# A change to a kernel

A Trainium2 kernel in raw Bass. Each change is traced through the code before it is run; then its result is given, and at the end why.

## The inputs

From the reference program:

~~~python
D_MODEL = 2048
BATCH = 1
SEQ = 256
DEPTH = 1
DEC_BATCH = 8
DEC_SEQ = 1
PAST_LEN = 256
PAGE_SIZE = 128
N_META = 16
SB_HEADS = 16
SB_HEAD_DIM = 64
D_ATTN = SB_HEADS * SB_HEAD_DIM
SB_SCALE = SB_HEAD_DIM ** -0.5
SB_BIAS_INIT = -7.0
Q_BLOCK = 128
D_CONV = D_MODEL // 2
CONV_WIDTH = 31
PEER_HEADS = 8
PEER_N_KEYS = 128
PEER_N_EXPERTS = PEER_N_KEYS * PEER_N_KEYS
PEER_QUERY_DIM = 256
PEER_HALF = PEER_QUERY_DIM // 2
PEER_TOPK = 16
PEER_TOKEN_CHUNK = 128
IN_COLS = 3 * D_ATTN + 2 * D_CONV + 2 * D_MODEL
SPLITS = (D_ATTN, 2 * D_ATTN, 3 * D_ATTN, 3 * D_ATTN + 2 * D_CONV, 3 * D_ATTN + 2 * D_CONV + D_MODEL)
RMS_EPS = 1e-6
LN_EPS = 1e-5
kernel_name = "hybrid_stickbreak_conformer_peer_step"
_drawn_inputs = setup_inputs
def setup_inputs(seed: int = 0) -> dict:
    key = jax.random.key(seed)
    ks = jax.random.split(key, 24)
    n_pages = PAST_LEN // PAGE_SIZE
    n_used = DEC_BATCH * n_pages
    n_pool = n_used + (n_used + 3) // 4
    f32 = jnp.float32
    def nrm(k, shape, scale):
        return jax.random.normal(k, shape, f32) * scale
    page_table = jax.random.permutation(ks[0], n_pool)[:n_used].reshape(DEC_BATCH, n_pages).astype(jnp.int32)
    return {
        'x_prompt': nrm(ks[1], (BATCH, SEQ, D_MODEL), 1.0),
        'x_sample': nrm(ks[2], (DEC_BATCH, DEC_SEQ, D_MODEL), 1.0),
        'cache_k': nrm(ks[3], (DEPTH, n_pool, PAGE_SIZE, SB_HEADS, SB_HEAD_DIM), 1.0),
        'cache_v': nrm(ks[4], (DEPTH, n_pool, PAGE_SIZE, SB_HEADS, SB_HEAD_DIM), 1.0),
        'state_conv': nrm(ks[5], (DEPTH, DEC_BATCH, CONV_WIDTH - 1, D_CONV), 0.5),
        'page_table': page_table,
        'meta_tokens': nrm(ks[6], (N_META, D_MODEL), 1.0),
        'norm_mix_g': 1.0 + nrm(ks[7], (DEPTH, D_MODEL), 0.02),
        'w_in': nrm(ks[8], (DEPTH, D_MODEL, IN_COLS), D_MODEL ** -0.5),
        'sb_bias': SB_BIAS_INIT + nrm(ks[22], (DEPTH, SB_HEADS), 0.1),
        'w_dw': nrm(ks[9], (DEPTH, CONV_WIDTH, D_CONV), CONV_WIDTH ** -0.5),
        'b_dw': nrm(ks[10], (DEPTH, D_CONV), 0.02),
        'conv_ln_g': 1.0 + nrm(ks[11], (DEPTH, D_CONV), 0.02),
        'conv_ln_b': nrm(ks[12], (DEPTH, D_CONV), 0.02),
        'w_branch_attn': nrm(ks[13], (DEPTH, D_ATTN, D_MODEL), D_ATTN ** -0.5),
        'w_branch_conv': nrm(ks[14], (DEPTH, D_CONV, D_MODEL), D_CONV ** -0.5),
        'w_out': nrm(ks[15], (DEPTH, D_MODEL, D_MODEL), D_MODEL ** -0.5),
        'norm_ffn_g': 1.0 + nrm(ks[16], (DEPTH, D_MODEL), 0.02),
        'w_query': nrm(ks[17], (DEPTH, D_MODEL, PEER_HEADS * PEER_QUERY_DIM), D_MODEL ** -0.5),
        'sub_keys': nrm(ks[18], (DEPTH, 2, PEER_N_KEYS, PEER_HALF), PEER_HALF ** -0.5),
        'expert_u': nrm(ks[19], (DEPTH, PEER_N_EXPERTS, D_MODEL), D_MODEL ** -0.5),
        'expert_v': nrm(ks[20], (DEPTH, PEER_N_EXPERTS, D_MODEL), 0.5 * PEER_HEADS ** -0.5),
        'norm_final_g': 1.0 + nrm(ks[21], (D_MODEL,), 0.02),
    }
def setup_inputs(seed=0):
    import zlib
    import numpy as np
    out = dict(_drawn_inputs(seed))
    spreads = {}
    factors = {'cache_k': 3.058,
     'cache_v': 2.873,
     'sb_bias': 8.0,
     'b_dw': 3.749,
     'conv_ln_g': 4.952,
     'conv_ln_b': 5.439,
     'w_branch_attn': 2.854,
     'norm_ffn_g': 4.301,
     'norm_final_g': 2.759}
    for name, (base, spread) in spreads.items():
        noise = np.random.default_rng([zlib.crc32(name.encode()), seed]).standard_normal(out[name].shape)
        drawn = base * np.exp(spread * noise) if base else spread * noise
        out[name] = __import__('jax').numpy.asarray(drawn.astype(out[name].dtype))
    for name, factor in factors.items():
        out[name] = (out[name] * factor).astype(out[name].dtype)
    return out
~~~

## The kernel

This version passes the check below. Parts that the changes do not touch are left out, as marked.

~~~python
from contextlib import ExitStack
import concourse.bass as bass
from concourse import mybir
F32 = mybir.dt.float32
F32R = mybir.dt.float32r
U32 = mybir.dt.uint32
I32 = mybir.dt.int32
ACT = mybir.ActivationFunctionType
ALU = mybir.AluOpType
AX_X = mybir.AxisListType.X
P = 128
D = 2048
# ... lines 13 to 24 left out
NK = 128
RMS_EPS, LN_EPS = 1e-6, 1e-5
HALF = 8
QT = HALF // 2
RAW, SPLIT = 4, 4
# ... lines 30 to 35 left out
PAIR_QRY = PAIR_OUT + T_QRY // 2
PAIR_U = PAIR_QRY + NK // 2
# ... lines 38 to 40 left out
GROUPS = (16, 32)
TG = sum(GROUPS)
TD = LIVE - TG
TT, RT = 3, 2
# ... lines 45 to 54 left out
def program(nc, ctx, weights, xT, gains, u_tiles, expert_v, v_rows, cache_k, cache_v, stateT, page_table, sb_bias,
# ... lines 56 to 90 left out
    gch = place("gch", at["sums"], [P, 3, TG])
    gw = place("gw", at["gch"], [P, TG])
    gu = place("gu", at["gw"], [P, TG])
# ... lines 94 to 169 left out
    gacc = place("gacc", at["wld"], [P, len(GROUPS), HALF * P])
# ... lines 171 to 201 left out
    gidx = place("gidx", at["chosen"], [P, 3, TG], I32)
# ... lines 203 to 210 left out
    gat = [place(f"gat{b}", at["fin_r"] + 4096 * b, [P, HALF * P]) for b in range(2)]
# ... lines 212 to 221 left out
    def sem(name):
        return ctx.enter_context(nc.semaphore(name))
    raw_in = [[sem(f"raw_in{s}_{r}") for r in range(2)] for s in range(RAW)]
    hi_done, lo_done, mm_done = sem("hi_done"), sem("lo_done"), sem("mm_done")
    tile_free = [sem("tile_free0"), sem("tile_free1")]
# ... lines 227 to 243 left out
    def split_hi(act, q0, k):
        act.wait_ge(raw_in[k // 2 % RAW][k % 2], 2 * q0 + 16 * (k // (2 * RAW)) + 16)
        act.wait_ge(mm_done, q0 + k + 1)
        nc.scalar.copy(hi[k % SPLIT][:], raw_quarter(k)).then_inc(hi_done, 1)
    def split_lo(dve, q0, k):
        dve.wait_ge(hi_done, q0 + k + 2 * RAW + 1)
        dve.wait_ge(mm_done, q0 + k + 1)
        nc.vector.tensor_tensor(lo[k % SPLIT][:], raw_quarter(k), hi[k % SPLIT][:].bitcast(F32),
                                ALU.subtract).then_inc(lo_done, 1)
    def tile_done(eng, i, b):
        eng.wait_ge(mm_done, 8 * i + 4 * b + 4 + SPLIT)
    def quarter_products(pe, q0, k, out, rhs, first, n, start, stop):
# ... lines 256 to 264 left out
        m.then_inc(mm_done, 1)
# ... lines 266 to 269 left out
    def pe_pairs(pe, first, last, rhs, n):
        with pe.Fori(first, last) as i:
            for b in range(2):
                pe.wait_ge(tile_free[b], i + 1)
# ... lines 274 to 297 left out
    def act_root(act, rt, nth, dim, e, n, at_bank=7):
        act.wait_ge(sum_ready, nth)
        nc.scalar.activation(rt[:, 0:n], ps[:, at_bank, 0:n], ACT.Abs_reciprocal_sqrt, bias=eps[:, e:e + 1],
                             scale=1.0 / dim).then_inc(root_ready, 1)
    def dve_rstd(dve, n, rt, rs, tp, nth, dim, e, at_bank=7):
        dve.wait_ge(root_ready, nth)
# ... lines 304 to 312 left out
    def norm_scaled(src, slots, s, j, g, rs, n):
        nc.vector.scalar_tensor_tensor(out=slots[:, s, 0:n], in0=src[:, j, 0:n],
                                       scalar=gain[:, g, j:j + 1] if isinstance(j, int) else gain[:, g, bass.ds(j, 1)],
                                       in1=rs[:, 0:n], op0=ALU.mult, op1=ALU.mult).then_inc(norm_ready, 1)
# ... lines 317 to 355 left out
        return NORM_AT.index(step) if step in NORM_AT else None
# ... lines 357 to 386 left out
    ZCOLS = [slice(0, (ZW + ZM) // 2), slice((ZW + ZM) // 2, ZW + ZM)]
# ... lines 388 to 400 left out
    with nc.Block() as block:
        @block.sync
        def _(sp):
# ... lines 404 to 421 left out
            for b in range(2):
                sp.wait_ge(tile_free[b], PAIR_V + 1)
# ... lines 424 to 433 left out
        def _(pool):
            pool.sem_inc(tile_free[0], 1)
            pool.sem_inc(tile_free[1], 1)
# ... lines 437 to 461 left out
            pool.wait_ge(tile_free[0], PAIR_Q + 1)
            pool.wait_ge(tile_free[1], PAIR_Q + 1)
            def page(n):
                cache = cache_k if n < NP else cache_v
                nc.gpsimd.indirect_dma_start(
                    ring[:, n % 4, :], None, cache,
                    bass.IndirectOffsetOnAxis(ap=rows[:, n % NP:n % NP + 1], axis=0)).then_inc(page_in[n % 4], 16)
# ... lines 469 to 499 left out
            pool.wait_ge(tile_free[0], PAIR_V + 1)
            pool.wait_ge(tile_free[1], PAIR_V + 1)
# ... lines 502 to 519 left out
        def _(act):
# ... lines 521 to 533 left out
            def copy_out(b):
                def f(i):
                    nc.scalar.copy(qkv[:, 2 * i + b, :], ps[:, b, 0:NT]).then_inc(tile_free[b], 1)
                return f
            def glu_gate(i):
                act.wait_ge(glu_done, i - PAIR_V + 1)
                nc.scalar.activation(sg[:], ps[:, 0, 0:NT], ACT.Sigmoid).then_inc(tile_free[0], 1)
            def gate_out(i, b):
                nc.scalar.copy(gates[:, 2 * (i - PAIR_GLU) + b, :], ps[:, b, 0:LIVE]).then_inc(tile_free[b], 1)
# ... lines 543 to 669 left out
        def _(pe):
            pe.sem_inc(o_done, 1)
            pe.sem_inc(mm_done, SPLIT)
# ... lines 673 to 687 left out
            pe.wait_ge(tile_free[0], PAIR_Q + 1)
            pe_tile_follow(pe, PAIR_Q, 0, h, NT, norm_lo, 0)
            pe.wait_ge(tile_free[1], PAIR_Q + 1)
# ... lines 691 to 696 left out
            def gate_tile(t):
                pe.wait_ge(tile_free[t % 2], PAIR_GLU + t // 2 + 1)
# ... lines 699 to 729 left out
            def suffix_sums(g):
                parts = sp_hi, sp_lo
                pe.wait_ge(sp_parts, 3 * (g + 1))
                for b in range(2):
                    o = ps[:, 2 + b, :]
                    last = o.rearrange("p (i c) -> p i c", i=2)[:, :, P:256]
# ... lines 736 to 789 left out
            for i in range(PAIR_V, PAIR_GLU):
                for b in range(2):
                    pe.wait_ge(tile_free[b], i + 1)
# ... lines 793 to 817 left out
        def _(dve):
# ... lines 819 to 830 left out
            def q_out(t):
                tile_done(dve, t // 2, t % 2)
                bank = t if t < 4 else t % 2
                nc.vector.scalar_tensor_tensor(out=qkv[:, t, 0:LIVE], in0=ps[:, bank, 0:LIVE], scalar=HD ** -0.5,
                                               in1=rstd[:, 0:LIVE], op0=ALU.mult, op1=ALU.mult)\
                    .then_inc(tile_free[t % 2], 1)
# ... lines 837 to 842 left out
            for k in range(4):
                split_lo(dve, 0, AHEAD + k)
                j = KD - 4 + k
                nc.vector.tensor_tensor(sqs[:, j, :], x[:, j, :], x[:, j, :], ALU.mult).then_inc(x_sq_dve, 1)
# ... lines 847 to 902 left out
            def page_heads(S):
                dve.wait_ge(page_used, NP + 8 * S + 8)
                nc.vector.tensor_tensor(vm[S][:].rearrange("p (h d) -> p h d", h=HEADS),
                                        ps[:, 2 + 2 * S:4 + 2 * S, :].rearrange("p a (h d) -> p (a h) d", d=HD),
                                        spread(mk16[:], 2, HD), ALU.mult).then_inc(vm_ready, 1)
            def glu_out(c):
                i = PAIR_V + c
                tile_done(dve, i, 1)
                dve.wait_ge(tile_free[0], i + 2)
# ... lines 912 to 919 left out
                dve.sem_inc(tile_free[1], 1)
            def first_tap(c):
                nc.vector.tensor_scalar(yc[:, c, 0:SEQ], cv[:, c, META:META + SEQ], dw[:, c, 0:1],
                                        cvec[:, 0, c:c + 1], ALU.mult, ALU.add).then_inc(tap_done, 1)
# ... lines 924 to 936 left out
            for i in range(PAIR_K, PAIR_GLU):
                b = i - PAIR_K
                for k in range(8):
# ... lines 940 to 942 left out
                    last = 2 * b + k // 4 - 1
# ... lines 944 to 1013 left out
            def softplus(g, part_of):
                dve.wait_ge(ln_done, g + 1)
                cols = ZCOLS[part_of]
                nc.vector.scalar_tensor_tensor(out=e[:, cols], in0=z[:, cols], scalar=0.0, in1=e[:, cols], op0=ALU.max,
                                               op1=ALU.add).then_inc(sp_ready, 1)
            def softplus_lo(g, part_of):
                dve.wait_ge(sp_parts, 3 * g + 1)
                cols = ZCOLS[part_of]
# ... lines 1022 to 1144 left out
    def mid_scalar(act):
        def sigmoid(q):
            t = slice(SIG * q, SIG * (q + 1))
            nc.scalar.activation(gates[:, t, :], gates[:, t, :], ACT.Sigmoid).then_inc(sig_done, 1)
        sigmoid(0)
        for m in range(32):
# ... lines 1151 to 1168 left out
            if m in (23, 25):
                js = slice(KC // 2 * ((m - 23) // 2), KC // 2 * ((m - 23) // 2 + 1))
                act.wait_ge(silu_done, KC)
                nc.scalar.copy(cv_p[0][:, js], yc[:, js]).then_inc(cv_hi, 1)
        with act.Fori(PAIR_CV, PAIR_BR) as i:
            for b in range(2):
# ... lines 1175 to 1177 left out
                nc.scalar.copy(mx[0][:, bass.ds(2 * n, 2), :], gates[:, bass.ds(2 * n, 2), :]).then_inc(mx_hi, 1)
        with act.Fori(PAIR_BR, PAIR_OUT) as i:
            for b in range(2):
# ... lines 1181 to 1184 left out
                nc.scalar.activation(raw2[0][:, t, :], x[:, t, 0:LIVE], ACT.Copy, scale=gain[:, 1, bass.ds(t, 1)])\
# ... lines 1186 to 1197 left out
        with act.Fori(PAIR_OUT + 1, PAIR_QRY) as i:
# ... lines 1199 to 1204 left out
    def mid_tensor(pe):
# ... lines 1206 to 1209 left out
        for n in range(8):
            i, b = PAIR_IN + n // 2, n % 2
            pe.wait_ge(tile_free[b], i + 1)
# ... lines 1213 to 1222 left out
        with pe.Fori(PAIR_CV, PAIR_BR) as i:
            for b in range(2):
                pe.wait_ge(tile_free[b], i + 1)
                branch_tile(i, b, cv_p)
        pe.wait_ge(tile_free[0], PAIR_BR + 1)
        pe_tile_follow(pe, PAIR_BR, 0, mx, LIVE, mx_lo, 0)
        pe.wait_ge(tile_free[1], PAIR_BR + 1)
        pe_tile(pe, PAIR_BR, 1, mx, LIVE)
        pe_pairs(pe, PAIR_BR + 1, PAIR_OUT, mx, LIVE)
        def scores(i, b):
            pe.wait_ge(tile_free[b], i + 2)
# ... lines 1234 to 1239 left out
        pe.wait_ge(tile_free[0], PAIR_OUT + 1)
        pe_tile_follow(pe, PAIR_OUT, 0, raw2, LIVE, raw2_lo, 0)
        pe_sum(pe, acc2, CALL[2], KD, LIVE)
        def query_tile(i, b, at=3):
            pe.wait_ge(tile_free[b], i + 1)
# ... lines 1245 to 1250 left out
        with pe.Fori(PAIR_OUT + 1, PAIR_QRY) as i:
# ... lines 1252 to 1254 left out
        pe.wait_ge(tile_free[0], PAIR_QRY + 1)
# ... lines 1256 to 1260 left out
        for q in range(2):
            m = pe.matmul(ps[0:PH * DEC, 4, NK * q:NK * q + NK], qdec[:, q].rearrange("p h t -> p (h t)"),
                          skT[:, q, :], start=True, stop=True)
        m.then_inc(dec_scored, 1)
    def mid_vector(dve):
        for m in range(32):
# ... lines 1267 to 1270 left out
            if 4 <= m < 8:
                for j in (2 * (m - 4), 2 * (m - 4) + 1):
                    nc.vector.scalar_tensor_tensor(out=yc[:, j, :], in0=ps[:, 6, 0:LIVE], scalar=-1.0 / DC,
                                                   in1=yc[:, j, :], op0=ALU.mult, op1=ALU.add)\
# ... lines 1275 to 1277 left out
            if 14 <= m < 18:
                for j in (2 * (m - 14), 2 * (m - 14) + 1):
                    nc.vector.tensor_tensor(yc[:, j, :], yc[:, j, :], rstd2[:], ALU.mult).then_inc(nrm_done, 1)
            if m in (24, 26):
                js = slice(KC // 2 * ((m - 24) // 2), KC // 2 * ((m - 24) // 2 + 1))
# ... lines 1283 to 1285 left out
            if m % 4 == 3:
# ... lines 1287 to 1289 left out
                nc.vector.tensor_tensor(gates[:, 2 * n:2 * n + 2, :], gates[:, 2 * n:2 * n + 2, :],
                                        ps[:, 2 * b:2 * b + 2, 0:LIVE], ALU.mult).then_inc(tile_free[b], 1)
        dve.wait_ge(sig_done, 2 * KD // SIG)
        dve.wait_ge(tile_free[0], PAIR_CV + 1)
        dve.wait_ge(tile_free[1], PAIR_CV + 1)
        with dve.Fori(PAIR_CV, PAIR_BR) as i:
            for b in range(2):
# ... lines 1297 to 1299 left out
                nc.vector.tensor_tensor(t2[:], gates[:, bass.ds(2 * n + KD, 2), :], ps[:, 2 * b:2 * b + 2, 0:LIVE],
                                        ALU.mult).then_inc(t1_done, 1)
                dve.wait_ge(t1_done, n + 1)
                nc.vector.tensor_tensor(gates[:, bass.ds(2 * n, 2), :], gates[:, bass.ds(2 * n, 2), :], t2[:],
                                        ALU.add).then_inc(mixed_done, 1)
                dve.sem_inc(tile_free[b], 1)
                dve.wait_ge(mx_hi, n + 1)
                nc.vector.tensor_tensor(mx[1][:, bass.ds(2 * n, 2), :], gates[:, bass.ds(2 * n, 2), :],
                                        mx[0][:, bass.ds(2 * n, 2), :].bitcast(F32), ALU.subtract)\
                    .then_inc(mx_lo, 2)
        dve.wait_ge(x_back, 16)
        with dve.Fori(PAIR_BR, PAIR_OUT) as i:
            for b in range(2):
# ... lines 1313 to 1318 left out
                dve.sem_inc(tile_free[b], 1)
                dve.wait_ge(raw2_hi, t + 1)
                dve.sem_inc(dve_go, 1)
                nc.vector.scalar_tensor_tensor(out=raw2[1][:, t, :], in0=x[:, t, 0:LIVE],
                                               scalar=gain[:, 1, bass.ds(t, 1)],
                                               in1=raw2[0][:, t, :].bitcast(F32), op0=ALU.mult,
                                               op1=ALU.subtract).then_inc(raw2_lo, 1)
        dve.sem_inc(sc_done, 2)
        def query_out(i, b):
            tile_done(dve, i, b)
            head = i - PAIR_OUT if isinstance(i, int) else bass.ds(i - PAIR_OUT, 1)
            nc.vector.tensor_tensor(qdec[:, b, head, :], ps[:, b, SEQ:LIVE],
                                    rstd2[:, SEQ:LIVE] if isinstance(i, int) else rstd2[:, SEQ:LIVE].unsqueeze(1),
                                    ALU.mult).then_inc(dec_query, 1)
            nc.vector.tensor_tensor(qry[:, b, 0:SEQ], ps[:, b, 0:SEQ], rstd2[:, 0:SEQ], ALU.mult)\
                .then_inc(tile_free[b], 1)
# ... lines 1335 to 1351 left out
        with dve.Fori(PAIR_OUT + 1, PAIR_QRY) as i:
# ... lines 1353 to 1362 left out
                keep_scores(j - 1, 1 - b)
                query_out(i, b)
        split_lo(dve, 8 * PAIR_QRY, AHEAD)
        keep_scores(2 * (PAIR_QRY - PAIR_OUT) - 1, 1)
    route, route_seen = sem("route"), sem("route_seen")
    u_out, w_in, w_mul = [sem("u_out0"), sem("u_out1")], [sem(f"w_in{h}") for h in range(3)], sem("w_mul")
    soft, soft_act, widx_made = sem("soft"), sem("soft_act"), sem("widx_made")
    w_added = [sem("w_added0"), sem("w_added1")]
    cell_step, poff_made = sem("cell_step"), sem("poff_made")
# ... lines 1372 to 1378 stand in the diff
    fin_sq, fin_gain, half_total = sem("fin_sq"), sem("fin_gain"), sem("half_total")
    PAIR_H = PAIR_QRY + DEC_PAIRS
    PAIR_R = PAIR_H + PH * HEAD_SPLITS // 8
    BATCH = 1
    BATCHES = PH // BATCH
    PAIR_S = [PAIR_H + HEAD_SPLITS * BATCH * (b + 1) // 8 for b in range(BATCHES)]
    SOFT = 5
    CELLS = 16 * PH * PK
    CHUNKS = NK // 4
    PAIR_W = PAIR_U - 10
    UP_CHUNKS = 3 * (PAIR_U - 1 - PAIR_W) + 1
    DROWS = PH * DEC
    rows_zero = sem("rows_zero")
    SEL = 16 * (2 + 2 * PH)
# ... lines 1393 to 1442 stand in the diff
                        half(p, i, k)
                    elif k == 6:
                        half(p, i, k, 1)
            after_pass(p)
    def chunk(i, k):
        n = 8 * i + k
        return bass.ds(n % NK if isinstance(i, int) else n, 2)
    def experts_sync(sp):
        def spill(i, b):
            sp.wait_ge(tile_free[b], i + 2)
            sp.dma_start(u_dram[2 * (i - PAIR_QRY) + b], ust[b][:]).then_inc(u_out[b], 16)
        def cells_in(m, h):
            sp.dma_start(wld[:, h], w_dram[bass.ds(4 * m, 4)].rearrange("n p t -> p n t")).then_inc(w_in[h], 16)
        def u_tiles_in(first, last):
            with sp.Fori(first, last) as i:
# ... lines 1458 to 1469 left out
        sp.dma_start(g_dram[0:TG - DEC, 0:2], gsel[P - TG + DEC:P, :, 0]).then_inc(sel_out, 16)
        sp.dma_start(g_dram[0:TG - DEC, 2], chosen[P - TG + DEC:P, 2, 1].rearrange("p h k -> p (h k)")).then_inc(sel_out, 16)
        for hd in range(PH):
            at_h, at_k = slice(DEC * hd, DEC * hd + DEC), slice(PK * hd, PK * hd + PK)
            sp.dma_start(g_dram[TG - DEC:TG, 0:2, at_k], gsel[at_h, :, 1, 0:PK]).then_inc(sel_out, 16)
            sp.dma_start(g_dram[TG - DEC:TG, 2, at_k], chosen[at_h, 2, 2, 0]).then_inc(sel_out, 16)
        u_tiles_in(PAIR_R + 2, PAIR_R + 5)
        sp.wait_ge(sel_out, SEL)
        for g, n in enumerate(GROUPS):
            rows_of = slice(G_FIRST[g], G_FIRST[g] + n)
            for r in range(P // n):
                sp.dma_start(gch[n * r:n * r + n, :, rows_of], g_dram[rows_of, :, n * r:n * r + n]).then_inc(sel_in, 16)
# ... lines 1482 to 1484 left out
        with sp.Fori(PAIR_W, PAIR_U - 1) as i:
# ... lines 1486 to 1494 left out
        for s in range(RAW):
            load_half(sp, 4 * (PAIR_U - 1) + s, s, u_tiles[4 * (PAIR_U - 1 - PAIR_QRY) + s])
            if s == 1:
                spill(PAIR_U - 3, 1)
                sp.wait_ge(w_mul, UP_CHUNKS)
                cells_in(UP_CHUNKS - 1, 0)
            if s == 3:
                spill(PAIR_U - 2, 0)
        for s in range(RAW):
            load_half(sp, C0 + s, s, expert_v[0, s])
            if s == 1:
                spill(PAIR_U - 2, 1)
            if s == 3:
                spill(PAIR_U - 1, 0)
        sp.wait_ge(w_mul, UP_CHUNKS + 1)
        cells_in(UP_CHUNKS, 1)
        def stream(first, last):
            with sp.Fori(first, last) as i:
                for s in range(RAW):
                    load_half(sp, C0 + 4 * i + s, s, expert_v[0, 4 * i + s])
        load_half(sp, C0 + RAW, 0, expert_v[0, RAW])
        spill(PAIR_U - 1, 1)
        for s in range(1, RAW):
            load_half(sp, C0 + RAW + s, s, expert_v[0, RAW + s])
        sp.wait_ge(w_mul, UP_CHUNKS + 4)
        cells_in(UP_CHUNKS + 1, 1)
# ... lines 1521 to 1523 left out
        for first, last in ((1, CHUNKS - UP_CHUNKS - 1), (CHUNKS - UP_CHUNKS - 1, NK // 8 - 1)):
            with sp.Fori(first, last) as i:
                for h in range(2):
                    for s in range(RAW):
                        load_half(sp, C0 + 8 * i + 4 * h + 4 + s, s, expert_v[0, 8 * i + 4 * h + 4 + s])
                        if first == 1 and h == 1 and s == 0:
                            sp.wait_ge(w_mul, UP_CHUNKS + i + 4)
                            cells_in(UP_CHUNKS + i + 1, 1)
                sp.dma_start(x2[:, bass.ds(i, 1)], x2_dram[:, bass.ds(i, 1)]).then_inc(x2_in, 16)
        stream(NK // 4 - 1, NK // 4)
        with sp.Fori(0, NK // 4) as i:
            for s in range(RAW):
                load_half(sp, C0 + NK + 4 * i + s, s, expert_v[1, 4 * i + s])
# ... lines 1537 to 1540 left out
    def experts_gpsimd(pool):
        pool.wait_ge(w_zeroed, 16 * NK // ZERO_N)
        nc.gpsimd.memset(chosen[:, :, 2], 0.0).then_inc(rows_zero, 1)
        nc.gpsimd.memset(gacc[:], 0.0).then_inc(gacc_zero, 1)
        pool.sem_inc(gat_used, 1)
        for b in range(2):
            pool.sem_inc(u_out[b], 1)
        def add_cells(hd, t, k):
            n = P if t == 0 else TD - P
            nc.gpsimd.indirect_dma_start(w_cells, bass.IndirectOffsetOnAxis(ap=widx[0:n, t, hd, k:k + 1], axis=0),
                                         chosen[0:n, 2, t, hd, k:k + 1], None, compute_op=ALU.add)\
                .then_inc(w_added[t], 16)
        for hd in range(PH):
            if hd % BATCH == 0:
                pool.wait_ge(soft, SOFT * (hd // BATCH + 1))
                pool.wait_ge(widx_made, RT * (hd // BATCH + 1))
            for t in range(RT):
                if hd:
                    pool.wait_ge(w_added[t], 16 * PK * hd)
                for k in range(PK):
# ... lines 1561 to 1584 stand in the diff
            if n == TG + 2:
                pool.wait_ge(mm_done, 2 * C0 + 2 * NK + SPLIT)
                nc.gpsimd.memset(gacc[:], 0.0).then_inc(gacc_zero, 1)
    def experts_scalar(act):
        def gelu(i, b):
            n = 2 * (i - PAIR_QRY) + b
            nc.scalar.activation(W[:, bass.ds(n, 1), :], ps[:, b:b + 1, 0:TD], ACT.Gelu_apprx_tanh)
            act.wait_ge(u_out[b], 16 * (i - PAIR_QRY) + 1)
            act.sem_inc(act_go, 1)
            nc.scalar.activation(ust[b][:], ps[:, b, TD:LIVE], ACT.Gelu_apprx_tanh).then_inc(tile_free[b], 1)
        def w_part(c, p, i, k):
            if p == 0:
                act.wait_ge(w_mul, CHUNKS + 3 if isinstance(i, int) and i else UP_CHUNKS + 3)
            act.wait_ge(mm_done, 2 * C0 + 2 * c)
# ... lines 1599 to 1610 left out
        def up_pairs(first, last):
            act_pairs(act, first, last, lambda i: gelu(i, 0), lambda i: gelu(i, 1))
# ... lines 1613 to 1619 left out
        act.wait_ge(sel_out, SEL)
        up_pairs(PAIR_R + 5, PAIR_U - 1)
        up_pair(PAIR_U - 1, lambda k: w_part(0, 0, 0, 0) if k == 7 else None)
        def after_pass(p):
            if p == 0:
                for n, m in enumerate((1, 0, 3, 2)):
                    act.wait_ge(mm_done, 2 * C0 + 2 * NK + SPLIT - 1 + n // 2)
                    if n % 2:
                        act.wait_ge(acc_hi, m + 1)
                    nc.scalar.copy(half_sum[:, 2 * m:2 * m + 2, :],
# ... lines 1630 to 1636 stand in the diff
            if p == 1 and isinstance(i, int) and i == LATE + 1:
                act.wait_ge(fin_sq, k + 1)
                scaled(k)
        halves(act, w_part, split_hi, between, after_pass)
        nc.scalar.activation(gw[:, 0:2], eps[:], ACT.Abs_reciprocal_sqrt)
        act.wait_ge(half_total, 2)
        for m in range(4):
            act.wait_ge(acc_done, 4 + m + 1)
            nc.scalar.square(half_sum[:, 2 * m:2 * m + 2, :], x2[:, HALF + 2 * m:HALF + 2 * m + 2, :]).then_inc(fin_sq, 1)
        act_root(act, fin_r[:, 0], 4, D, 0, LIVE, bank(0))
# ... lines 1647 to 1649 left out
    def experts_vector(dve):
# ... lines 1651 to 1661 left out
        def top16(rows, tiles, scores, out, q0, base):
# ... lines 1663 to 1682 left out
            ts = slice(0, tiles)
# ... lines 1684 to 1709 left out
            for q in range(2):
# ... lines 1711 to 1716 left out
                step(nc.vector.tensor_tensor(m, m, spread(idx1f[rows, ts, q, :], 2, PK), ALU.mult))
# ... lines 1718 to 1721 left out
        def weights_of(b):
            tiles, heads = TT if b == 0 else RT, slice(BATCH * b, BATCH * b + BATCH)
# ... lines 1724 to 1729 left out
        def soft_second(b):
# ... lines 1731 to 1736 left out
            nc.vector.tensor_tensor(w, w, spread(back, 3, PK), ALU.mult).then_inc(soft, 1)
        def cells_of(b):
            heads = slice(BATCH * b, BATCH * b + BATCH)
            first, second = (chosen[:, q, 0:RT, heads] for q in range(2))
# ... lines 1741 to 1744 left out
            nc.vector.tensor_scalar(wsum[:], second, float(P), None, ALU.mult).then_inc(cell_step, 1)
            dve.wait_ge(cell_step, 2 * b + 1)
            nc.vector.tensor_tensor(wsum[:], wsum[:], first, ALU.add).then_inc(cell_step, 1)
            dve.wait_ge(cell_step, 2 * b + 2)
            for t in range(RT):
                nc.vector.tensor_scalar(widx[:, t, heads], wsum[:, t], float(TD),
                                        part[:, 0:1] if t == 0 else poff[:, 2:3], ALU.mult,
# ... lines 1752 to 1756 left out
        nc.vector.tensor_scalar(poff[:, 2:3], part[:, 0:1], float(P), None, ALU.add).then_inc(poff_made, 1)
# ... lines 1758 to 1762 left out
        step(nc.vector.tensor_copy(shd[0:DROWS, 0], ps[0:DROWS, 4, 0:2 * NK].rearrange("p (q n) -> p q n", q=2)))
        dve.wait_ge(route, seen["steps"])
        dve.sem_inc(route_seen, 1)
        top16(slice(0, DROWS), 1, shd, lambda q: chosen[0:DROWS, q, 2:3, 0:1, :], q0, 0)
        assert seen["split"] <= 8 * DEC_PAIRS
# ... lines 1768 to 1770 left out
        for hd in range(PH):
# ... lines 1772 to 1780 left out
            top16(slice(0, P), RT, sh, lambda q: chosen[:, q, 0:RT, hd:hd + 1, :], q0, base)
            lo_next(q0, HEAD_SPLITS * (hd % 2 + 1) - seen["split"])
        def sel_from_choices():
            nc.vector.tensor_scalar(poff[:, 0:1], part[:, 0:1], float(TG - DEC - P), None, ALU.add).then_inc(sel_made, 1)
            nc.vector.tensor_tensor(mod8.rearrange("p (h t) -> p h t", t=DEC),
                                    ident[:].rearrange("p (h t) -> p h t", t=DEC),
                                    spread(iota[:, 0:DEC], 1, P // DEC), ALU.mult).then_inc(sel_seen, 1)
# ... lines 1788 to 1790 left out
            nc.vector.tensor_scalar(poff[:, 1:2], poff[:, 1:2], float(TG - DEC), None,
                                    ALU.add).then_inc(sel_made, 1)
            first, second = (chosen[:, q, 1:3].rearrange("p t h k -> p t (h k)") for q in range(2))
            nc.vector.scalar_tensor_tensor(out=gsel[:, 1], in0=first, scalar=float(NK), in1=second,
                                           op0=ALU.mult, op1=ALU.add).then_inc(sel_made, 1)
            nc.vector.scalar_tensor_tensor(out=gsel[:, 0], in0=second, scalar=float(P), in1=first,
                                           op0=ALU.mult, op1=ALU.add).then_inc(sel_seen, 1)
            dve.wait_ge(sel_seen, 3)
            dve.wait_ge(sel_made, 2)
            for t in range(2):
                nc.vector.tensor_scalar(gsel[:, 0, t], gsel[:, 0, t], float(TG), poff[:, t:t + 1],
                                        ALU.mult, ALU.add).then_inc(sel_made, 1)
            for g, n in enumerate(GROUPS):
                nc.vector.tensor_reduce(same[:, G_FIRST[g]:G_FIRST[g] + n], ident[:].rearrange("p (r t) -> p t r", t=n),
# ... lines 1805 to 1814 stand in the diff
            nc.vector.tensor_tensor(wv, wv, wld[:, h], ALU.mult).then_inc(w_mul, 1)
        def w_part(c, p, i, k):
            dve.wait_ge(whi_done, c + 1)
            dve.wait_ge(mm_done, 2 * C0 + 2 * c)
# ... lines 1819 to 1866 stand in the diff
                nc.vector.tensor_reduce(total[:, t], half_sum[:, :, t].rearrange("p j t -> p t j"), AX_X, ALU.add)\
                    .then_inc(half_total, 1)
        def after_pass(p):
            if p == 0:
                dve.wait_ge(x2_in, 16 * KD)
            def hi_part(m):
                a = HALF * p + 2 * m
                nc.vector.tensor_tensor(x2[:, a:a + 2, 0:TD], x2[:, a:a + 2, 0:TD], ps[:, bank(2 * m):bank(2 * m) + 2, 0:TD],
                                        ALU.add).then_inc(acc_hi, 1)
            def lo_part(m):
# ... lines 1877 to 1880 left out
            for m in (0, 2):
                dve.wait_ge(mm_done, 2 * C0 + 2 * NK * (p + 1) + SPLIT - (1 + p) * (1 - m // 2))
# ... lines 1883 to 1900 left out
        def lo_pairs(first, last):
            with dve.Fori(first, last) as i:
# ... lines 1903 to 1908 left out
        def weighed(i, h):
            if h == 0:
                for b in range(2):
                    dve.wait_ge(tile_free[b], i + 1)
            times_up(3 * (i - PAIR_W) + h, h, i - PAIR_W)
        with dve.Fori(PAIR_W, PAIR_U - 1) as i:
# ... lines 1915 to 1918 left out
        for k in range(8):
            split_lo(dve, 8 * (PAIR_U - 1), AHEAD + k)
            if k == 1:
                weighed(PAIR_U - 1, 0)
        w_part(0, 0, 0, 0)
        halves(dve, w_part, split_lo, between, after_pass)
        dve_rstd(dve, LIVE, fin_r[:, 0], fin_r[:, 1], fin_r[:, 2], 4, D, 0, bank(0))
        for q in range(4):
            dve.wait_ge(fin_gain, HALF if q < 2 else KD if q == 3 else KD - 4)
            nc.vector.tensor_tensor(x2[:, 4 * q:4 * q + 4, :], x2[:, 4 * q:4 * q + 4, :],
                                    spread(fin_r[:, 1], 1, 4), ALU.mult).then_inc(y_done, 1)
    def experts_tensor(pe):
        pe.wait_ge(tile_free[1], PAIR_QRY + 1)
        pe_tile(pe, PAIR_QRY, 1, h2, LIVE)
        pe_pairs(pe, PAIR_QRY + 1, PAIR_U, h2, LIVE)
        def f(c, k, r, start, stop, again=False):
            pe.wait_ge(wlo_done, c + 1)
            pe.wait_ge(hi_done, 2 * C0 + 2 * c + r + 2 * RAW + 1)
            a, b = hi[(2 * k + r) % SPLIT], lo[(2 * k + r) % SPLIT]
            for j in range(QT):
# ... lines 1939 to 1941 left out
                if isinstance(c, int) and c == 0 and r == 1 and j >= 2:
                    pe.wait_ge(tile_free[j - 2], PAIR_U + 1)
                pe.matmul(ps[:, bank(QT * r + j), 0:2 * TD], a[:, j], whl[k // 2 % 2][:, k % 2].rearrange("p a n -> p (a n)"),
                          start=start, stop=False, skip_group_check=True)
            pe.wait_ge(lo_done, 2 * C0 + 2 * c + r + 2 * RAW + 1)
# ... lines 1947 to 1949 left out
            m.then_inc(mm_done, 1)
        for p in range(2):
            for k in range(4):
                for r in range(2):
                    f(NK * p + k, k, r, k == 0, False, p == 1 and k == 0)
            with pe.Fori(1, NK // 4 - 1) as i:
                for k in range(4):
                    for r in range(2):
                        f(NK * p + 4 * i + k, k, r, False, False)
# ... lines 1959 to 1961 left out
            for n, (k, r) in enumerate(ends):
                if n == (6 if p == 0 else 4):
                    pe.wait_ge(gat_used, TG * (p + 1) + 1)
                    for j in range(HALF):
                        for g, n_g in enumerate(GROUPS):
                            t = G_FIRST[g]
                            pe.matmul(ps[:, bank(j), 2 * TD + t:2 * TD + t + n_g], gacc[:, g, P * j:P * j + P],
                                      same[:, t:t + n_g], start=False, stop=True, skip_group_check=True)
                f(NK * p + NK - 4 + k, k, r, False, k == 3)
# ... lines 1971 to 1998 left out
def build(nc, arrays):
# ... lines 2000 to 2003 left out
    args["expert_v"] = args["expert_v"].rearrange("(a n) (h d) -> h n a d", a=NK, h=2)
# ... lines 2005 to 2009 left out
    values.insert(order.index("expert_v") + 1, rows)
    trunk(nc, *values)
def kernel(**inputs):
# ... lines 2013 to 2022 left out
    tokens = np.concatenate([a["x_prompt"][0], a["x_sample"][:, 0], a["meta_tokens"]], axis=0)
# ... lines 2024 to 2030 left out
    weights = np.concatenate([w_in[order], w_br, tiles(a["w_out"][0]), tiles(a["w_query"][0])], axis=0)
    u = a["expert_u"][0].reshape(NK, NK, 2, HALF, P).transpose(1, 2, 4, 3, 0)
# ... lines 2033 to 2053 left out
    prompt = np.concatenate([kv[:, LIVE:], kv[:, :SEQ]], axis=1)[:, None, None]
# ... lines 2055 to 2058 left out
~~~

## The check

Each version is built for the chip and then run in the instruction-level simulator with its race detector on. The run must end, and the outputs must be finite and agree with the reference within bounds. A version can fail by a data race, a semaphore race, a deadlock, NaN or inf, wrong values, a read of memory that it has not written, or a refusal by the build. The simulator fills memory that was never written with NaN and refuses most reads of bytes that still belong to an earlier tile.

## Change 1, to the kernel above

~~~diff
--- before.py
+++ after.py
@@ -1372,7 +1372,7 @@
     sel_made, sel_out, sel_in, idx_made = sem("sel_made"), sem("sel_out"), sem("sel_in"), sem("idx_made")
     sel_seen = sem("sel_seen")
     gat_in, gat_used = [sem(f"gat_in{b}") for b in range(3)], sem("gat_used")
-    gu_in = [sem(f"gu_in{g}") for g in range(len(GROUPS))]
+    gu_in = [sem(f"gu_in{m}") for m in range(3)]
     gw_made, gacc_zero = sem("gw_made"), sem("gacc_zero")
     x2_in, whi_done, wlo_done, acc_done = sem("x2_in"), sem("whi_done"), sem("wlo_done"), sem("acc_done")
     y_done, acc_hi, acc_lo = sem("y_done"), sem("acc_hi"), sem("acc_lo")
@@ -1393,50 +1393,35 @@
     C0 = 4 * PAIR_U
     LATE = NK // 8 - 4
     FIRST = 4
-    LATE_ADDS = [(0, 2, 4, 6), (0, 2, 4, 6), (0, 2, 4, 6), (0, 2, 3, 4)]
-    assert CHUNKS - UP_CHUNKS == FIRST and 4 * (LATE - FIRST + 4) == TG and 3 * (NK // 8) == TG and GROUPS == (16, 32)
-    SECOND = FIRST + GROUPS[0] // 4
+    ROUND = 3
+    assert CHUNKS - UP_CHUNKS == FIRST and ROUND * (NK // 8) == TG and GROUPS == (16, 32)
     G_FIRST = [sum(GROUPS[:g]) for g in range(len(GROUPS))]
-    def group_of(j):
-        return max(g for g in range(len(GROUPS)) if j >= G_FIRST[g])
-    THREE = 4 * (LATE - FIRST)
-    def row_slot(n):
-        return n % 2 if n < THREE else (n - THREE) % 3
-    def slot_uses(n):
-        return n // 2 if n < THREE else (n - THREE) // 3 + (THREE // 2 if row_slot(n) < 2 else 0)
+    def in_rounds(t, g):
+        return t.rearrange("p (i m) -> p i m", m=ROUND)[:, :, slice(2, 3) if g == 0 else slice(0, 2)]
+    def group_cols(t, g):
+        return t[:, G_FIRST[g]:G_FIRST[g] + GROUPS[g]].rearrange("p (i m) -> p i m", m=1 + g)
     assert HEAD_SPLITS % 4 == 0 and PAIR_S[-1] == PAIR_R and PAIR_R + 5 - PAIR_QRY <= SPARE_PAIR
     def bank(j):
         return (j + 2) % 8
     def gather_rows(n):
-        q, m = (n - TG) // 3, (n - TG) % 3
-        j = n if n < TG else GROUPS[0] + 2 * q + m if m < 2 else q
-        index = gidx[:, 1 + n // TG, j:j + 1]
-        nc.gpsimd.indirect_dma_start(gat[row_slot(n)][:], None, v_rows,
-                                     bass.IndirectOffsetOnAxis(ap=index, axis=0)).then_inc(gat_in[row_slot(n)], 16)
+        index = gidx[:, 1 + n // TG, n % TG:n % TG + 1]
+        nc.gpsimd.indirect_dma_start(gat[n % ROUND][:], None, v_rows,
+                                     bass.IndirectOffsetOnAxis(ap=index, axis=0)).then_inc(gat_in[n % ROUND], 16)
     def halves(eng, w_part, split, between, after_pass):
-        def half(p, i, k, last=2):
+        def half(p, i, k, last=2, cells=False):
             c = NK * p + 8 * i + k
             for r in range(last):
                 split(eng, C0 * 2 + 2 * (c - k), 2 * k + AHEAD + r)
             if k % 2 == 0 and last == 2:
                 w_part(c + 2, p, i, k + 2)
-            between(p, i, k)
+            between(p, i, k, cells)
         for p in range(2):
-            if p == 0:
-                with eng.Fori(0, FIRST) as i:
+            for k in range(8):
+                half(p, 0, k, cells=p == 0)
+            for first, last in ((1, FIRST), (FIRST, LATE)) if p == 0 else ((1, LATE),):
+                with eng.Fori(first, last) as i:
                     for k in range(8):
-                        half(0, i, k)
-                for first, last in ((FIRST, SECOND), (SECOND, LATE)):
-                    between(0, None, None)
-                    with eng.Fori(first, last) as i:
-                        for k in range(8):
-                            half(0, i, k)
-            else:
-                for k in range(8):
-                    half(1, 0, k)
-                with eng.Fori(1, LATE) as i:
-                    for k in range(8):
-                        half(1, i, k)
+                        half(p, i, k, cells=p == 0 and first == 1)
             for i in range(LATE, NK // 8):
                 for k in range(8):
                     if p == 0 or i < NK // 8 - 1 or k < 6:
@@ -1561,24 +1546,22 @@
                     add_cells(hd, t, k)
         for b in range(2):
             pool.wait_ge(u_out[b], 16 * NK // 2 + 1)
-        pool.wait_ge(idx_made, 3)
+        pool.wait_ge(idx_made, 3 * len(GROUPS))
         def gather_u(j):
+            if j >= ROUND:
+                pool.wait_ge(gu_in[j % ROUND], 16 * (j // ROUND))
             nc.gpsimd.indirect_dma_start(gu[:, j:j + 1], None, u_rows,
                                          bass.IndirectOffsetOnAxis(ap=gidx[:, 0, j:j + 1], axis=0))\
-                .then_inc(gu_in[group_of(j)], 16)
-        for j in range(GROUPS[0]):
-            pool.wait_ge(mm_done, 2 * C0 + SPLIT + 3 * j)
+                .then_inc(gu_in[j % ROUND], 16)
+        for j in range(ROUND):
             gather_u(j)
-        words = 0
+        pool.wait_ge(mm_done, 2 * C0 + SPLIT)
         for n in range(TG):
-            if n >= 2:
-                while words < min(2 * n + 5, GROUPS[1]):
-                    pool.wait_ge(mm_done, 2 * C0 + SPLIT + 3 * GROUPS[0] + 2 * words)
-                    gather_u(GROUPS[0] + words)
-                    words += 1
-            if n >= 2 and n != THREE + 2:
-                pool.wait_ge(gat_used, n if n < THREE + 2 else n - 1)
+            if n >= ROUND:
+                pool.wait_ge(gat_used, n - 1)
             gather_rows(n)
+            if n + ROUND < TG:
+                gather_u(n + ROUND)
         for n in range(TG, 2 * TG):
             pool.wait_ge(gat_used, n - 1)
             gather_rows(n)
@@ -1630,7 +1613,7 @@
                                    ps[:, bank(2 * m):bank(2 * m) + 2, TD:TD + LIVE]).then_inc(acc_lo, 1)
         def scaled(j):
             nc.scalar.activation(x2[:, j, :], x2[:, j, :], ACT.Copy, scale=gain[:, 2, j:j + 1]).then_inc(fin_gain, 1)
-        def between(p, i, k):
+        def between(p, i, k, cells):
             if p == 1 and isinstance(i, int) and i == LATE:
                 act.wait_ge(acc_done, k // 2 + 1)
                 nc.scalar.square(half_sum[:, k, :], x2[:, k, :]).then_inc(fin_sq, 1)
@@ -1805,10 +1788,12 @@
                                         AX_X, ALU.add)
         def idx_from_sel():
             dve.wait_ge(sel_in, 16 * sum(P // n for n in GROUPS))
-            nc.vector.tensor_copy(gidx[:, 0], gch[:, 0]).then_inc(idx_made, 1)
-            for p in range(2):
-                nc.vector.tensor_scalar(gidx[:, 1 + p], gch[:, 1], 2.0, float(p), ALU.mult,
-                                        ALU.add).then_inc(idx_made, 1)
+            for g in range(len(GROUPS)):
+                nc.vector.tensor_copy(in_rounds(gidx[:, 0], g), group_cols(gch[:, 0], g)).then_inc(idx_made, 1)
+                for p in range(2):
+                    nc.vector.tensor_scalar(in_rounds(gidx[:, 1 + p], g), group_cols(gch[:, 1], g), 2.0, float(p), ALU.mult,
+                                            ALU.add).then_inc(idx_made, 1)
+                nc.vector.tensor_copy(in_rounds(gw[:], g), group_cols(gch[:, 2], g)).then_inc(gw_made, 1)
         def times_up(m, h, nth):
             dve.wait_ge(w_in[h], 16 * nth + 16)
             wv = W[:, bass.ds(4 * m, 4), :]
@@ -1819,48 +1804,42 @@
             parts = whl[k // 2 % 2]
             nc.vector.tensor_tensor(parts[:, :, 1], W[:, chunk(i, k), :], parts[:, :, 0].bitcast(F32),
                                     ALU.subtract).then_inc(wlo_done, 2)
-        def add_rows(g, n, j, b, nth):
-            dve.wait_ge(gat_in[b], 16 * nth + 16)
-            dve.wait_ge(gat_used, n + 1)
-            nc.vector.scalar_tensor_tensor(out=gacc[:, g], in0=gat[b][:], scalar=gw[:, bass.ds(j, 1)],
+        def weigh_rows(i):
+            for m in range(ROUND):
+                dve.wait_ge(gu_in[m], 16 * i + 16)
+            dve.wait_ge(gw_made, i + len(GROUPS))
+            cols = bass.ds(ROUND * i, ROUND)
+            nc.vector.tensor_tensor(gw[:, cols], gu[:, cols], gw[:, cols], ALU.mult).then_inc(gw_made, 1)
+        def add_rows(p, i, m):
+            g = 1 - m // 2
+            if p == 0:
+                dve.wait_ge(gw_made, i + len(GROUPS) + 1)
+            dve.wait_ge(gat_in[m], 16 * (i + p * (NK // 8)) + 16)
+            dve.wait_ge(gat_used, p * TG + ROUND * i + m + 1)
+            nc.vector.scalar_tensor_tensor(out=gacc[:, g], in0=gat[m][:], scalar=gw[:, bass.ds(ROUND * i + m, 1)],
                                            in1=gacc[:, g], op0=ALU.mult, op1=ALU.add).then_inc(gat_used, 1)
-        def weigh_rows(g):
-            rows_of = slice(G_FIRST[g], G_FIRST[g] + GROUPS[g])
-            dve.wait_ge(gu_in[g], 16 * GROUPS[g])
-            nc.vector.tensor_tensor(gw[:, rows_of], gu[:, rows_of], gch[:, 2, rows_of], ALU.mult).then_inc(gw_made, 1)
-            dve.wait_ge(gw_made, g + 1)
-        weighed_groups = [0]
-        def between(p, i, k):
-            if i is None:
-                weigh_rows(weighed_groups[0])
-                dve.wait_ge(gacc_zero, 1)
-                weighed_groups[0] += 1
-                return
+        def between(p, i, k, cells):
             static = isinstance(i, int)
-            if p == 0 and not static and not weighed_groups[0] and k == 3:
-                for b in range(2):
-                    dve.wait_ge(tile_free[b], PAIR_U + 1)
+            first = static and i == 0
+            if cells and k == 3:
+                if first:
+                    for b in range(2):
+                        dve.wait_ge(tile_free[b], PAIR_U + 1)
                 times_up(i + UP_CHUNKS, 1, i + UP_CHUNKS // 3)
-            if p == 0 and static:
-                if k in LATE_ADDS[i - LATE]:
-                    j = 4 * (i - FIRST) + LATE_ADDS[i - LATE].index(k)
-                    add_rows(group_of(j), j, j, row_slot(j), slot_uses(j))
-            elif p == 0 and weighed_groups[0] and k % 2 == 0:
-                j = 4 * (i - FIRST) + k // 2
-                add_rows(weighed_groups[0] - 1, j, j, k // 2 % 2, 2 * (i - FIRST) + k // 4)
-            if p == 1 and static and i == 0 and k % 2:
+            if p == 0 and k == (4 if first else 1):
+                weigh_rows(i)
+            if p == 1 and first and k % 2:
                 a = k - 1
                 dve.wait_ge(acc_lo, 4)
                 dve.wait_ge(acc_hi, 4)
                 nc.vector.tensor_tensor(x2[:, a:a + 2, :], x2[:, a:a + 2, :], half_sum[:, a:a + 2, :],
                                         ALU.add).then_inc(acc_done, 1)
-            adds = (0, 2, 4) if static and i == NK // 8 - 1 else (2, 4, 6)
-            if p == 1 and k in adds:
+            adds = (5, 6, 7) if p == 0 and first else (0, 2, 4) if static and i == NK // 8 - 1 else (2, 4, 6)
+            if k in adds:
                 m = adds.index(k)
-                if static and i == 0 and m == 0:
-                    dve.wait_ge(gacc_zero, 2)
-                add_rows(1 - m // 2, TG + 3 * i + m, GROUPS[0] + 2 * i + m if m < 2 else i,
-                         row_slot(TG + m), i + slot_uses(TG + m))
+                if first and m == 0:
+                    dve.wait_ge(gacc_zero, 1 + p)
+                add_rows(p, i, m)
             if p == 1 and static and i == LATE + 1 and k % 4 == 0:
                 dve.wait_ge(fin_sq, HALF)
                 t = slice(LIVE // 2 * (k // 4), LIVE // 2 * (k // 4 + 1))
~~~

### Trace

1. The diff, in order.
- `gu_in` goes from one semaphore per group (2) to three, one per position in a round.
- `LATE_ADDS`, `SECOND`, `group_of`, `THREE`, `row_slot` and `slot_uses` go. `ROUND = 3`, `in_rounds` and `group_cols` come. `in_rounds` views `gidx` and `gw` of 48 columns as 16 rounds of 3, and `group_cols` views `gch` by group.
- `gather_rows(n)` uses column `n % TG` and slot `gat[n % 3]`.
- `halves` peels trip 0 in both passes. Pass 0 then runs `Fori(1, 4)` and `Fori(4, 12)`, and `between` gains `cells`.
- GpSimd waits for `idx_made` 6. It gathers words 0..2, waits once on `mm_done`, then interleaves row and word gathers.
- ACT's `between` takes the new argument.
- `idx_from_sel` writes `gidx` in round order, copies weights into `gw` and increments `gw_made` once per group.
- The Vector side has new `weigh_rows(i)`, `add_rows(p, i, m)` and `between`.

2. Index order. `group_cols(t, 0)` is columns 0:16 as [P,16,1], and `in_rounds(t, 0)` is [P,16,1] at position 2. `group_cols(t, 1)` is 16:48 as [P,16,2], and `in_rounds(t, 1)` is positions 0:2. Shapes match. Round i holds tokens 16+2i, 16+2i+1 and then i. `g = 1 - m // 2` gives group 1 for m = 0, 1 and group 0 for m = 2, so each row goes into the right `gacc` half. All 48 columns of `gidx[:, 0]`, `gidx[:, 1]`, `gidx[:, 2]` and `gw` are written. Six `idx_made` increments meet the wait `3 * len(GROUPS)` = 6. Operands are Vector on SBUF with an fp32 to int32 conversion, as in the removed lines.

3. Is `gw` still free when `idx_from_sel` writes it, earlier than before? It is placed at `at["gch"]`; its neighbours in time and the call site of `idx_from_sel` are in lines left out. Nothing printed shows another user of those bytes apart from ACT's final `gw[:, 0:2]`, which comes after both passes. Columns 0 and 1 are last read at pass 1, i = 0, k = 2 and 4. The `acc_done` increment at k = 7 follows them on Vector's FIFO, and ACT waits for `acc_done` 4 at i = LATE, k = 6. That end closes; the early end stays unseen.

4. Third row slot. The printed placement makes two `gat` buffers, while the old `row_slot` already returned 2 for n = 34, so the third is made in a left-out line. Its first use moves from n = 34 to n = 2. Whether those bytes are busy early in pass 0 cannot be read here.

5. Slot reuse and counts. `gat_used` starts at 1 by `pool.sem_inc(gat_used, 1)`. Add j waits for j+1 and leaves j+2. `gather_rows(n)` for n >= 3 waits for n-1, which is add n-3 done, the previous user of slot n % 3. n = 3 waits for 2 (add 0); n = 47 waits for 46 (add 44). In pass 1, n = 48 waits for 47 (add 45), n = 49 for 48 and n = 50 for 49 (add 47). `gat_in[m]` is awaited at 16(i + 16p) + 16, and n // 3 = i + 16p. The counts agree, with one DMA in flight per semaphore.

6. Word gathers. `gather_u(j)` first waits for `gu_in[j % 3]` at 16*(j // 3), so one DMA is in flight per semaphore, as the Trainium skill's DMA page asks. j = 3 waits for 16 and j = 47 for 240. `weigh_rows(i)` waits for all three at 16i+16. Words 3i..3i+2 are issued after row gathers 3i-3..3i-1, the last of which needs `gat_used` 3i-2, that is, add 3i-4 of round i-2. No cycle arises here.

7. `times_up` under `cells`. Trips 0..3 give m = 28..31 with `nth` = i+9. `w_in[1]` was used by m = 1, 4, .. 25, nine times, so nth 9 is right for m = 28. The sync engine waits for `w_mul` 32 before cells 29, and for `UP_CHUNKS + i + 4` after that. All fit an initial count of 3, and k = 3 is the old position. The `tile_free` waits stay at trip 0, and the count only rises. The static trip 0 gives `w_part` the bound `UP_CHUNKS + 3` because `i` is 0. Pass 0's loops reach row 97, below 112, so that bound suffices.

8. `gacc` zeroing. `gacc_zero` is awaited at 1 in pass 0 and at 2 in pass 1, each before m = 0. The second memset follows gather n = 50, whose wait shows add 47 done, and the `mm_done` wait for pass 0's products. PE's wait `gat_used >= 49` in pass 0 is met by add 47.

9. `gw_made` by trip in pass 0. `idx_from_sel` gives 2. `weigh_rows(i)` waits for i+2 and leaves i+3. `add_rows(0, i, m)` waits for `i + len(GROUPS) + 1` = i+3.
- i = 0: weigh at k = 4 makes it 3; adds at k = 5, 6, 7 need 3.
- i = 1: weigh at k = 1 makes it 4; adds at k = 2, 4, 6 need 4.
- i = 7: weigh at k = 1 makes it 10; adds need 10.
- i = 14: weigh at k = 1 makes it 17; adds at k = 2, 4, 6 need 17.

10. Does the last trip hold the same order? The line is `adds = (5, 6, 7) if p == 0 and first else (0, 2, 4) if static and i == NK // 8 - 1 else (2, 4, 6)`. At i = 15 in pass 0, `first` is false, `static` is true and i equals 15, so `adds` is (0, 2, 4). The weighing line is `if p == 0 and k == (4 if first else 1)`, so `weigh_rows(15)` is at k = 1. `halves` calls `half(0, 15, 0)`, since `p == 0 or ...` holds, and `half` calls `between` for k = 0.

11. At k = 0, `add_rows(0, 15, 0)` executes `dve.wait_ge(gw_made, 18)`. The count is 2 + 15 = 17. The only printed increment left is in `weigh_rows(15)`, one step later on the same in-order Vector stream. Could a hidden increment supply the 18th? The removed code waited for `gw_made` at 1 and 2 right after its own two increments, so an extra one would have broken those waits' meaning; no printed line gives one. ACT's final write to `gw` carries no increment.

12. Consequence. Vector stops before the remaining splits of pass 0. PE waits for `lo_done`, `wlo_done` and `gat_used` 49; ACT and GpSimd stall behind `mm_done` and `gat_used`. Nobody else raises `gw_made`, so the wait is never met on any schedule. Pass 1 has no such wait because of `if p == 0`.

13. Weighing. The stall at pass 0, i = 15, k = 0 is certain from printed lines. Overlaps for the earlier `gw` write and the earlier third-slot write are only possible and rest on left-out placements; they would surface sooner if real. The forecast is a hang on `gw_made`, 17 against 18.

Verdict before the run: it deadlocks (chance of passing: 3 in 100).

### Result

The version deadlocked.

~~~text
DeadlockException: Deadlock detected!
simulate(): machine quiescent with 14 timeline(s) still parked — deadlock:
  Core 0: DVE waits for an instruction of its own.
  The program has branches, so an instruction said to be still to come may never run.
  Core 0: DVE is stuck at I-18904 (EventSemaphore, just before kernel.py:1819): gw_made (Sem242) is 17 and must be >= 18. DVE I-18916 (TensorTensor, kernel.py:1812) would add 1, but comes 8 instructions after this wait, on the same engine.
  Core 0: PE is stuck at I-14877 (Matmult, kernel.py:1927): lo_done (Sem109) is 1245 and must be >= 1246. DVE I-18908 (TensorTensor, kernel.py:251) would add 1, but comes 3 instructions after I-18904, where DVE is stuck; 106 more instructions would add to it.
  Core 0: ACT is stuck at I-12746 (TensorCopy, kernel.py:247): mm_done (Sem110) is 1241 and must be >= 1242. PE I-14807 (Matmult, kernel.py:1927) adds 1 on each pass of its loop, and PE is stuck in that loop at I-14877; 39 more instructions would add to it.
  Core 0: PL is stu
~~~

## Trying a fix

Steps 10 and 11 found this: DVE's I-18904 is the `gw_made` wait, 17 against 18, and I-18916 is `weigh_rows(15)`, issued behind it. `weigh_rows` must precede the first add; moving it to k = 0 keeps the last trip's early adds ahead of PE's `gat_used` wait.

~~~diff
--- before.py
+++ after.py
@@ -1827,5 +1827,5 @@
                         dve.wait_ge(tile_free[b], PAIR_U + 1)
                 times_up(i + UP_CHUNKS, 1, i + UP_CHUNKS // 3)
-            if p == 0 and k == (4 if first else 1):
+            if p == 0 and k == (4 if first else 0):
                 weigh_rows(i)
             if p == 1 and first and k % 2:
~~~

At k = 0 `weigh_rows(15)` now raises `gw_made` to 18 before `add_rows(0, 15, 0)` waits for it; other trips keep weighing before adding. The earlier `gu_in` wait is safe: words 45 to 47 follow row gather 44, which needs only add 41 of trip 13. Pass 1 has no such wait. The remaining risk is an overlap of the third `gat` slot or the early `gw` and `gu` writes, whose placements are partly left out. Chance of passing: 88 in 100.

The patched version passed the check.

The run confirms the cure: the weighing now precedes the adds in every trip of pass 0. The run was not on a chip. `weigh_rows(i)` and its `gu_in` waits come one step earlier in trips 1 to 14 as well, where k = 1 sufficed. In the forecast "words 45 to 47 follow row gather 44" holds for word 47 only: words 45 and 46 follow gathers 42 and 43. The bound by add 41 stands.

## Why change 1 failed

The deciding rule comes from the code and the message: a wait whose count cannot be reached without an increment that comes after it in the same in-order stream never ends. In the kernel above, `weigh_rows(g)` made the increment and then waited for it, before the adds of its group, and `add_rows` had no `gw_made` wait. A chip would hang too, since the Trainium skill gives VectorE a strict FIFO queue. No chip run was made.

The trace in hindsight. Steps 9 to 11 decided it, and step 12 names PE, ACT and GpSimd among the engines that stall in consequence. Steps 3 and 4 left two doubts on left-out lines: the earlier write of `gw` and the earlier first use of the third row slot. The patched version keeps both and passed, so neither fails the simulator's check; that pass settles nothing about a chip. Step 7's initial count of 3 for `w_mul` also rested on left-out lines.

To carry over. When a producer and its consumers are scheduled by step number inside a peeled or special-cased loop, check every variant of the schedule, the last trip included, for a wait whose count needs an increment that its own engine makes only after that wait. A wait before an engine's own increment is sound when earlier increments, or another engine's, meet its count: `weigh_rows(i)` waits for `gw_made` at i+2 before it raises it to i+3.
